# A change to a kernel

A Trainium2 kernel in raw Bass. Each change is traced through the code before it is run; then its result is given, and at the end why.

## The inputs

From the reference program:

~~~python
D_MODEL = 1024
BATCH = 1
SEQ = 256
DEPTH = 1
DEC_BATCH = 8
DEC_SEQ = 8
PAST_LEN = 2048
PAGE_SIZE = 128
HEAD_DIM = 64
MIX_WIDTH = D_MODEL
CONV_CH = MIX_WIDTH // 4
CONV_K = 31
NSA_HEADS = MIX_WIDTH // 2 // HEAD_DIM
NSA_KV_HEADS = max(1, NSA_HEADS // 4)
GQA_GROUP = NSA_HEADS // NSA_KV_HEADS
CMP_BLOCK = 64
SEL_BLOCK = 64
N_SEL = 16
WINDOW = 512
Q_BLOCK = 64
FORCE_SCORE = 1e4
RET_HEADS = MIX_WIDTH // 4 // HEAD_DIM
RET_CHUNK = 128
N_EXPERTS = 32
TOP_K = 4
D_FF = D_MODEL
SWIGLU_LIMIT = 7.0
SWIGLU_ALPHA = 1.702
MOE_BLOCK = 128
PLE_DIM = 256
DEEPNORM_ALPHA = (2 * DEPTH) ** 0.25
DEEPNORM_BETA = (8 * DEPTH) ** -0.25
LN_EPS = 1e-5
NEG_INF = -1e30
TINY = 1e-30
COL_CONV = 2 * CONV_CH
COL_Q = NSA_HEADS * HEAD_DIM
COL_KV = 6 * NSA_KV_HEADS * HEAD_DIM
COL_GATE = 3 * NSA_HEADS
COL_RET = 4 * RET_HEADS * HEAD_DIM
IN_COLS = COL_CONV + COL_Q + COL_KV + COL_GATE + COL_RET
kernel_name = 'hybrid_conv_nsa_retention_moe_decoder_step'
~~~

The reference program's inputs, by name, type and shape:

~~~text
x_prompt: float32 [1, 256, 1024]
x_sample: float32 [8, 8, 1024]
p_prompt: float32 [1, 1, 256, 256]
p_sample: float32 [1, 8, 8, 256]
cache_nsa_kv: float32 [1, 160, 128, 4, 2, 64]
cache_win_kv: float32 [1, 8, 512, 2, 2, 64]
state_ret: float32 [1, 8, 4, 64, 64]
state_conv: float32 [1, 8, 30, 256]
page_table: int32 [8, 16]
w_in: float32 [1, 1024, 2840]
w_out: float32 [1, 1024, 1024]
conv_w: float32 [1, 31, 256]
conv_b: float32 [1, 256]
conv_ln_g: float32 [1, 256]
conv_ln_b: float32 [1, 256]
ret_norm_g: float32 [1, 256]
ln1_g: float32 [1, 1024]
ln1_b: float32 [1, 1024]
w_router: float32 [1, 1024, 32]
b_router: float32 [1, 32]
w_up: float32 [1, 32, 1024, 2048]
b_up: float32 [1, 32, 2048]
w_down: float32 [1, 32, 1024, 1024]
b_down: float32 [1, 32, 1024]
w_ple: float32 [1, 256, 1024]
w_plg: float32 [1, 1024, 1024]
ln2_g: float32 [1, 1024]
ln2_b: float32 [1, 1024]
~~~

## The kernel

This version passes the check below. Parts that the changes do not touch are left out, as marked.

~~~python
import math
F = 4
D, NPR, NB, TS = 1024, 256, 8, 8
NSM = NB * TS
NT = NPR + NSM
KT = D // 128
HD, HEADS, KV, GQ = 64, 8, 2, 4
PAST, PAGE = 2048, 128
NPG = PAST // PAGE
WIN = 512
RH, CC, CK = 4, 256, 31
NE, TOPK, FF, PLE = 32, 4, 1024, 256
CAP = 128
ROUNDS = -(-NT // CAP)
# ... lines 15 to 17 left out
MT = [128, 128, 64]
TQ, TCK, TSK, TWK, TRQ, TRK, TA, TG, TCV, TSV, TWV, TGATE, TRV, TRG = 0, 4, 5, 6, 7, 9, 11, 13, 15, 16, 17, 18, 19, 21
NTILE = 23
def const_layout():
# ... lines 22 to 26 left out
    for group in (sizes, late):
        at = 0
# ... lines 29 to 33 left out
def constants():
    import numpy as np
    lay, n, n_late, late = const_layout()
    early, retention = np.zeros((128, n), np.float32), np.zeros((128, n_late), np.float32)
# ... lines 38 to 48 left out
    b2, g, i, t = r // 64, r // 32 % 2, r // 8 % 4, r % 8
# ... lines 50 to 55 left out
    ds = q[None, :] - q[:, None]
# ... lines 57 to 74 left out
    for k in range(4):
        ok = (q[None, :] // 8 == (2 * k + b2)[:, None]) & ((q % 8)[None, :] <= t[:, None])
# ... lines 77 to 79 left out
    put("pick", np.stack([(q[:, None] == ((2 * k + b2) * 8 + t)[None, :]) * 1.0 for k in range(4)], 1))
# ... lines 81 to 89 left out
    return early, retention
def jobs():
# ... lines 92 to 118 left out
    out += [(w, m, c) for m in range(3) for c in range(2) for w in ("plg", "ple")]
    out += [("rank", m) for m in range(3)] + [("count",), ("GT",)]
    out += [("bd", m, c) for m in range(3) for c in range(2)]
    return {n: k for k, n in enumerate(out)}
def build(nc, A, O):
# ... lines 124 to 130 stand in the diff
    LAY, NCONST, NLATE, LATE = const_layout()
    TE, VE, SE, GE = nc.tensor, nc.vector, nc.scalar, nc.gpsimd
    ctx = ExitStack()
    with ctx:
        def sem(name):
# ... lines 136 to 142 stand in the diff
        top_i = ctx.enter_context(nc.sbuf_tensor("top_i", [128, 3, 8], u32))
        conv_w = ctx.enter_context(nc.sbuf_tensor("conv_w", [128, 2, CK + 1], f32))
        psum = ctx.enter_context(nc.psum_tensor("psum", [128, 8, 512], f32))
        def split(a, dims):
            if len(dims) == 1:
                return a
            names = "abcd"[:len(dims)]
# ... lines 150 to 177 stand in the diff
        def const(name, *dims):
            o, n = LAY[name]
            return split((late_sb if name in LATE else early_sb)[:, o:o + n], dims or (n,))
        ident, ones = const("ident"), const("ones")
        rc = Cut(R0, M0)
# ... lines 183 to 185 left out
        xT = Cut(M0, X0).take(KT, NT)
        mixT = Cut(M0, X0).take(KT, NT)
        hT = mixT
        xc = Cut(X0, SIZE)
        w_in = Cut(X0 + 3 * 1024, SIZE).take(4, KT, 128)
        win = xc.take(4, 2, 512)
        PT = xc.take(22, 128)
        assert xc.at <= X0 + 3072 + 4096
        xc.at = X0 + 3072 + 4096
        convP, convS, convY = xc.take(2, CK - 1 + NPR), xc.take(2, NB, CK - 1 + TS), xc.take(2, NT)
        vecs = xc.take(3, CC)
        cm, vcr = xc.take(NB, 2, 32), xc.take(2, 128)
        pc2 = Cut(X0, X0 + 3072 + 4096)
# ... lines 199 to 201 left out
        v_wide = Cut(X0, X0 + 2048).take(RH, NB, 64)
# ... lines 203 to 212 left out
        su = Cut(U0 + 11 * NT, C0)
        S, Qbd, Vnew = su.take(2688), su.take(NB, 64), su.take(128)
        ru = Cut(U0 + 11 * NT, C0)
# ... lines 216 to 218 left out
        conv_t = Cut(C0 - NPR, C0).take(NPR)
        assert ru.at <= C0 - NPR and su.at <= C0 - NPR
        acc = Cut(U0, C0).take(3, D)
        h = Cut(U0 + 3 * D, C0).take(3, D)
        ln = Cut(R0, M0).take(4, D)
        ec = Cut(X0, SIZE)
        wr, br, pT = ec.take(KT, NE), ec.take(NE), ec.take(2, NT)
        bup = ec.take(NE, 16)
        NI = ROUNDS * NE
        rank_all, gate_all = ec.take(3, NI + 8), ec.take(3, NI + 8)
        Mk, G = ec.take(3, NE), ec.take(3, NE)
        lg, etmp, top8, idxf, g4 = ec.take(NE), ec.take(NE), ec.take(8), ec.take(8), ec.take(8)
# ... lines 231 to 243 stand in the diff
        batch_means = sem("batch_means")
        conv_in, vec_in, wout_in, plg_in, ple_in = sem("conv_in"), sem("vec_in"), sem("wout_in"), sem("plg_in"), sem("ple_in")
        sin_in, xrow_in, ln1_in, ln2_in, moe_in = sem("sin_in"), sem("xrow_in"), sem("ln1_in"), sem("ln2_in"), sem("moe_in")
        vnew_in = sem("vnew_in")
        conv_e, conv_ready = sem("conv_e"), sem("conv_ready")
        gsig_ready, qbd_ready = sem("gsig_ready"), sem("qbd_ready")
        means_ready, cmp_max, cmp_exp, pcm_ready = sem("means_ready"), sem("cmp_max"), sem("cmp_exp"), sem("pcm_ready")
        pgc_ready = sem("pgc_ready")
        s_max, s_exp, s_fac, s_scaled = sem("s_max"), sem("s_exp"), sem("s_fac"), sem("s_scaled")
        pmean_ready, pc_max, pc_exp, pc_ready = sem("pmean_ready"), sem("pc_max"), sem("pc_exp"), sem("pc_ready")
        p_max, p_exp, p_fac, p_scaled = sem("p_max"), sem("p_exp"), sem("p_fac"), sem("p_scaled")
        kd_ready, qd_ready, rets_ready = sem("kd_ready"), sem("qd_ready"), sem("rets_ready")
        ret_e, ret_done, convn_in, conv_sig, mix_ready = sem("ret_e"), sem("ret_done"), sem("convn_in"), sem("conv_sig"), sem("mix_ready")
# ... lines 257 to 263 stand in the diff
        y_stored, var_ready, std_ready = sem("y_stored"), sem("var_ready"), sem("std_ready")
        y_ready, scattered, added, y_out = sem("y_ready"), sem("scattered"), sem("added"), sem("y_out")
        rows_out, states_out, wincopy_out, conv_out = sem("rows_out"), sem("states_out"), sem("wincopy_out"), sem("conv_out")
        dve_step, act_step, pool_step, dve_loop, dve_tail = sem("dve_step"), sem("act_step"), sem("pool_step"), sem("dve_loop"), sem("dve_tail")
        def bank(job):
            return JOB[job] % 8
        def ps(job):
            return psum[:, bank(job), :]
        def full(eng, job):
            eng.wait_ge(bank_full[bank(job)], JOB[job] // 8 + 1)
# ... lines 274 to 278 left out
        def steps(eng, s, start=0):
            n = [0]
            def seen(ins):
                n[0] += 1
                ins.then_inc(s, 1)
# ... lines 284 to 289 stand in the diff
        @block.sync
        def _(sp):
            sp.dma_start(page_ids[:, :], A["page_table"]).then_inc(ids_in, 16)
            page_regs = [sp.alloc_register(f"page{n}") for n in range(4)]
            def page_value(reg):
                return sp.snap(reg, min_val=0, max_val=A["pages"].shape[0] - 1)
            def page_loads(b, dst, part, here):
                with sp.Fori(0, NPG // 4) as k:
                    sp.load(page_regs, page_ids[0:1, bass.ds(k * 4 + b * NPG, 4)])
                    pages = [page_value(reg) for reg in page_regs]
                    for n, page in enumerate(pages):
                        sp.dma_start(dst[:, bass.ds(k * 1024 + n * 256, 256)],
                                     A["pages"][bass.ds(page, 1), :, part * 256:part * 256 + 256].rearrange("a p n -> (a p) n")).then_inc(here, 16)
            def cmp_load(b):
                if b >= 2:
                    sp.wait_ge(batch_means, b - 1)
                page_loads(b, cmp_slot[:, b % 2].rearrange("p a b c -> p (a b c)"), 0, cmp_here[b % 2])
            def sel_load(b):
                if b >= 4:
# ... lines 309 to 315 stand in the diff
            for b in (0, 1):
                cmp_load(b)
            for b in (0, 1):
                sel_load(b)
# ... lines 320 to 324 left out
            sp.dma_start(late_sb, A["late"]).then_inc(late_in, 16)
            sp.dma_start(s_in, A["state_ret"]).then_inc(sin_in, 16)
            sp.dma_start(w_ple, A["w_ple"]).then_inc(ple_in, 16)
# ... lines 328 to 330 left out
            sp.dma_start(w_out, A["w_out"]).then_inc(wout_in, 16)
            full(sp, ("o", 3))
            sp.dma_start(w_plg, A["w_plg"]).then_inc(plg_in, 16)
# ... lines 334 to 342 left out
            sp.dma_start(pT, A["pT"]).then_inc(moe_in, 16)
            sp.dma_start(bup, A["b_up"]).then_inc(moe_in, 16)
            sp.dma_start(bdn[0:NE, :], A["b_down"]).then_inc(moe_in, 16)
            up = A["w_up"].rearrange("e (k p) n -> e k p n", p=128)
# ... lines 347 to 382 stand in the diff
                return TE.matmul(out, lhsT, rhs, start=start, stop=stop, skip_group_check=True)
            def turn(out, in_):
                return TE.transpose(out, in_, ident[0:in_.shape[0], 0:in_.shape[0]])
            def close(ins, job):
                ins.then_inc(bank_full[bank(job)], 1)
            def tok(m):
                return slice(m * 128, m * 128 + MT[m])
            pe.wait_ge(x_in, 16)
            for j in range(NTILE):
# ... lines 392 to 394 left out
                for k in range(KT):
                    last = mm(ps(job)[:, 0:NT], w_in[:, j % 4, k], xT[:, k], k == 0, k == KT - 1)
# ... lines 397 to 411 left out
            for p in range(4):
                last = mm(ps(("gates",))[:, 24 * p:24 * p + 24], const("pick", 4, 128)[0:64, p], gsig[0:64, 2], True, True)
# ... lines 414 to 416 left out
            half = [slice(b2 * 64, b2 * 64 + 64) for b2 in range(2)]
            def sample_cmp(p):
                job = ("sc", p)
                open_bank(pe, job)
                for b2 in range(2):
                    last = mm(ps(job)[half[b2], 0:32], Qbd[:, 2 * p + b2], cm[:, 2 * p + b2, 0], True, True)
                close(last, job)
            def sample_values(p):
                job = ("vc", p)
                open_bank(pe, job)
                for b2 in range(2):
                    last = turn(ps(job)[0:32, b2 * 128:b2 * 128 + 128], cm[:, 2 * p + b2, 1])
                close(last, job)
            def sample_importance(p):
# ... lines 431 to 433 left out
                close(mm(ps(job)[:, 0:32], const("headsum"), pcm, True, True), job)
            def sample_scores(p):
                for c in range(6):
                    job = ("sw", p, c)
                    open_bank(pe, job)
                    for b2 in range(2):
                        b = 2 * p + b2
                        pe.wait_ge(sel_here[b % 4], 16 * 17 * (b // 4 + 1))
                        if c == 0:
                            last = mm(ps(job)[half[b2], :], Qbd[:, b], win[:, b % 4, 0], True, True)
                        elif c == 1:
                            mm(ps(job)[half[b2], 0:64], Qbd[:, b], uT[:, TWK, NPR:NT], True, True)
# ... lines 446 to 452 stand in the diff
                out = ps(job)[:, cols]
# ... lines 454 to 460 stand in the diff
            sample_cmp(0)
            sample_importance(0)
            sample_values(0)
            for p in range(4):
# ... lines 465 to 494 left out
            def prompt_scores(qi, hh):
                i, g = hh % 4, hh // 4
                gp = slice(g * 64, g * 64 + 64)
# ... lines 498 to 501 left out
                mm(ps(job)[:, 0:Kq], q, uT[gp, TSK, 0:Kq], True, True)
                close(mm(ps(job)[:, 256:256 + Kq], q, uT[gp, TWK, 0:Kq], True, True), job)
            for qi in range(2):
                for g in range(2):
                    job = ("pc", qi, g)
                    open_bank(pe, job)
                    gp = slice(g * 64, g * 64 + 64)
                    for i in range(4):
                        last = mm(ps(job)[:, 4 * i:4 * i + 4], uT[gp, TQ + i, qi * 128:qi * 128 + 128], cmp_p[gp, 0], True, True)
# ... lines 511 to 616 left out
            for m in range(3):
# ... lines 618 to 620 left out
                for k in range(4):
                    src = (convR if k < 2 else retR)[0:MT[m], m, (k % 2) * 128:(k % 2) * 128 + 128]
# ... lines 623 to 638 left out
            for m in range(3):
                for c in range(2):
                    job = ("hT", m, c)
                    open_bank(pe, job)
                    pe.wait_ge(h_ready, m + 1)
# ... lines 644 to 667 left out
            for m in range(3):
                job = ("rank", m)
                open_bank(pe, job)
                for j in range(m + 1):
                    w = const("lower") if j == m else ones
                    last = mm(ps(job)[0:MT[m], 0:NE], w[0:MT[j], 0:MT[m]], Mk[0:MT[j], j], j == 0, j == m)
# ... lines 674 to 676 left out
            for j in range(3):
                last = mm(ps(job)[:, 0:NE], ones[0:MT[j], :], Mk[0:MT[j], j], j == 0, j == 2)
# ... lines 679 to 681 left out
            for m in range(3):
                last = turn(ps(job)[0:NE, tok(m)], G[0:MT[m], m])
            close(last, job)
            freed(pe, ("GT",))
            for m in range(3):
                for c in range(2):
                    job = ("bd", m, c)
                    open_bank(pe, job)
                    close(mm(ps(job)[0:MT[m], :], GTs[0:NE, tok(m)], bdn[0:NE, c * 512:c * 512 + 512], True, True), job)
            for job in list(JOB)[-8:]:
                freed(pe, job)
            def gather(i1):
                pe.wait_ge(P_ready, i1)
                for k in range(KT):
                    if k == 4:
                        pe.wait_ge(PGT_ready, i1)
                    for m in range(3):
                        last = mm(psum[:, 6 + k // 4, (k % 4) * CAP:(k % 4 + 1) * CAP], h[0:MT[m], m, k * 128:k * 128 + 128],
                                  P[0:MT[m], m], m == 0, m == 2)
                last.then_inc(gathered, 1)
            def scatter(i):
                pe.wait_ge(y_ready, i + 1)
                pe.wait_ge(PGT_ready, i + 1)
                for n in range(6):
# ... lines 706 to 708 left out
                    mm(psum[:, 6 + c, :], PGT[0:CAP, m * 128:m * 128 + 128], y[0:CAP, c * 512:c * 512 + 512], True, True)\
                        .then_inc(scattered, 1)
            gather(1)
            n_ready = items_ready
            pe.wait_ge(n_ready, 1)
            n_items = pe.value_load(items_i[0:1, 0:1], min_val=NE, max_val=NI)
            with pe.Fori(0, ROUNDS) as r:
                with pe.If(n_items > r * NE):
# ... lines 717 to 730 stand in the diff
                        for m in range(3):
                            last = turn(psum[:, 7, tok(m)], PG[0:MT[m], m])
                        last.then_inc(PG_turned, 1)
                        pe.wait_ge(hu_ready, i * 4 + 4)
                        for half_ in range(2):
                            for s in range(2):
                                for j in range(4 * half_, 4 * half_ + 4):
                                    cols = hu[:, 2 * j * 128 + s:2 * (j + 1) * 128:2]
# ... lines 739 to 754 stand in the diff
            seen = steps(act, act_step)
            def root(n, v):
                act.wait_ge(var_ready, n + 1)
                SE.activation(v, v, ACT.Sqrt).then_inc(std_ready, 1)
            def take(job, *pairs):
                full(act, job)
                for dst, src in pairs:
                    last = SE.activation(dst, src, ACT.Copy)
                last.then_inc(bank_free[bank(job)], 1)
# ... lines 764 to 772 left out
            for j in range(NTILE):
                full(act, ("proj", j))
                scale = 0.125 if j in (TQ, TQ + 1, TQ + 2, TQ + 3, TRK, TRK + 1) else 1.0
                SE.activation(uT[:, j], ps(("proj", j))[:, 0:NT], ACT.Copy, scale=scale).then_inc(bank_free[bank(("proj", j))], 1)
# ... lines 777 to 780 left out
            SE.activation(uT[:, TG:TG + 2], uT[:, TG:TG + 2], ACT.Sigmoid).then_inc(conv_e, 1)
            for m in range(3):
# ... lines 783 to 787 left out
                SE.activation(gsig[0:M, m], gateR[0:M, m], ACT.Sigmoid).then_inc(gsig_ready, 1)
# ... lines 789 to 792 left out
            act.dma_start(Vnew[0:64], kvR[0:64, 2, 5]).then_inc(vnew_in, 16)
            act.dma_start(Vnew[64:128], kvR[0:64, 2, 3]).then_inc(vnew_in, 16)
            def exp_s(p, n):
                a, b = ((0, 576), (576, 2688))[n]
                act.wait_ge(s_max, 2 * p + n + 1)
                SE.activation(S[:, a:b], S[:, a:b], ACT.Exp, bias=nmx[:, n + 1:n + 2],
                              accum_out=sums[:, n + 1:n + 2]).then_inc(s_exp, 1)
            def scale_s(p, n):
                a, b = ((0, 576), (576, 2688))[n]
                act.wait_ge(s_fac, 2 * p + n + 1)
                SE.activation(S[:, a:b], S[:, a:b], ACT.Copy, scale=fac[:, n + 1:n + 2]).then_inc(s_scaled, 1)
            for p in range(4):
                exp_s(p, 0)
                act.wait_ge(cmp_max, p + 1)
                SE.activation(st, st, ACT.Exp, bias=nmx[:, 0:1], accum_out=sums[:, 0:1]).then_inc(cmp_exp, 1)
# ... lines 808 to 818 left out
            SE.activation(pcs, pcs, ACT.Exp).then_inc(pc_exp, 1)
            def soften(m):
                Kq = 128 * (m // 8 + 1)
                for b2 in range(2):
                    act.wait_ge(p_max, 2 * m + b2 + 1)
                    SE.activation(Sp[:, m % 4, b2, 0:Kq], Sp[:, m % 4, b2, 0:Kq], ACT.Exp, bias=nmxp[:, m % 4, b2:b2 + 1],
                                  accum_out=sump[:, m % 4, b2:b2 + 1]).then_inc(p_exp, 1)
            def scale_p(m):
                act.wait_ge(p_fac, m + 1)
                Kq = 128 * (m // 8 + 1)
                for b2 in range(2):
                    last = SE.activation(Sp[:, m % 4, b2, 0:Kq], Sp[:, m % 4, b2, 0:Kq], ACT.Copy, scale=facp[:, m % 4, b2:b2 + 1])
# ... lines 831 to 845 left out
            SE.activation(sig[:, 0:2], rgR[:, 0:2], ACT.Sigmoid).then_inc(ret_e, 1)
            SE.activation(sig[0:64, 2], rgR[0:64, 2], ACT.Sigmoid).then_inc(ret_e, 1)
# ... lines 848 to 851 left out
            for m in range(3):
                act.wait_ge(convn_in, m + 1)
                M = MT[m]
                SE.activation(sig[0:M, m], convR[0:M, m], ACT.Sigmoid).then_inc(conv_sig, 1)
            for m in range(3):
                root(6 + m, rstd2[0:MT[m]])
            for m in range(3):
                M = MT[m]
                act.wait_ge(top_ready, m + 1)
                SE.activation(g4[0:M, 0:4], top8[0:M, 0:4], ACT.Exp, bias=r1[0:M, 0:1], accum_out=r1[0:M, 1:2]).then_inc(top_exp, 1)
            for m in range(3):
                M = MT[m]
                for c in range(2):
                    job = ("plg", m, c)
                    full(act, job)
                    if m or c:
                        freed(act, ("ple", m, 0) if c else ("ple", m - 1, 1))
# ... lines 869 to 875 stand in the diff
            with act.Fori(0, ROUNDS) as r:
# ... lines 877 to 893 stand in the diff
        @block.vector
        def _(dve):
            seen = steps(dve, dve_step)
            def take(job, *pairs):
                full(dve, job)
                for dst, src in pairs:
                    last = VE.tensor_copy(dst, src)
                last.then_inc(bank_free[bank(job)], 1)
                freed(dve, job)
# ... lines 903 to 908 left out
            def normed(seen, src, dst, n, width, mvt, stt, rs):
                for k in range(n):
                    w = width // n
                    seen(VE.bn_stats(stt[:, k], src[:, k * w:(k + 1) * w]))
                seen(VE.bn_aggr(mvt, stt[:, 0:n]))
                inverse_root(seen, rs, mvt[:, 1:2])
                seen(VE.tensor_scalar(dst, src, mvt[:, 0:1], rs, SUB, MUL))
# ... lines 916 to 918 left out
            def cache_means(b):
                dve.wait_ge(cmp_here[b % 2], 16 * NPG * (b // 2 + 1))
                for kind in range(2):
                    last = VE.tensor_reduce(cm[:, b, kind].rearrange("p (a b) -> p a b", b=2),
                                            cmp_slot[:, b % 2, :, kind].rearrange("p a (b s) -> p a b s", b=2), AX, ADD)
# ... lines 924 to 933 left out
            VE.tensor_tensor(convP[:, :, CK - 1:], uT[:, TA:TA + 2, 0:NPR], uT[:, TG:TG + 2, 0:NPR], MUL)
            for k in range(2):
                last = VE.tensor_tensor(convS[:, k, :, CK - 1:], uT[:, TA + k, NPR:NT].rearrange("p (b t) -> p b t", t=TS),
                                        uT[:, TG + k, NPR:NT].rearrange("p (b t) -> p b t", t=TS), MUL)
# ... lines 938 to 964 left out
            def add_bias(p):
                if p:
                    full(dve, ("pt", p - 1, 5))
                for c in range(6):
# ... lines 969 to 974 left out
                    else:
                        at = 640 + 512 * (c - 2)
# ... lines 977 to 1022 left out
            for p in range(4):
# ... lines 1024 to 1034 left out
                src = ps(("o", p))[:, 0:128].rearrange("p (b g i t) -> p b g i t", b=2, g=2, i=4)
# ... lines 1036 to 1076 left out
            VE.tensor_tensor(pcs, pcs, mc8.unsqueeze(2).to_broadcast([128, 16, 4]), SUB).then_inc(pc_max, 1)
# ... lines 1078 to 1199 left out
            dve.wait_ge(states_out, 32)
            for m in range(3):
# ... lines 1202 to 1210 left out
                VE.tensor_tensor(h[0:M, m], h[0:M, m], ln[0:M, 1], ADD).then_inc(h_ready, 1)
            dve.wait_ge(h_ready, 3)
# ... lines 1213 to 1219 left out
            for m in range(3):
                M, job = MT[m], ("router", m)
                full(dve, job)
                VE.tensor_tensor(lg[0:M], ps(job)[0:M, 0:NE], br[0:M], ADD).then_inc(bank_free[bank(job)], 1)
# ... lines 1224 to 1227 left out
                VE.tensor_scalar(r1[0:M, 0:1], top8[0:M, 0:1], -1.0, None, MUL).then_inc(top_ready, 1)
# ... lines 1229 to 1242 left out
            for m in range(3):
                M = MT[m]
                for c in range(2):
                    cols = slice(c * 512, c * 512 + 512)
                    freed(dve, ("plg", m, c))
                    s = sg[0:M, 0:512]
                    job = ("ple", m, c)
# ... lines 1250 to 1256 left out
            for m in range(3):
                M, job = MT[m], ("rank", m)
                full(dve, job)
                VE.scalar_tensor_tensor(out=lg[0:M], in0=ps(job)[0:M, 0:NE], scalar=1e4, in1=Mk[0:M, m], op0=ADD, op1=MUL)\
                    .then_inc(bank_free[bank(job)], 1)
                freed(dve, job)
                for r in range(ROUNDS):
                    VE.tensor_scalar(rank_all[0:M, m, r * NE:(r + 1) * NE], lg[0:M], -1e4 - CAP * r, None, ADD)
                    last = VE.tensor_copy(gate_all[0:M, m, r * NE:(r + 1) * NE], G[0:M, m])
# ... lines 1266 to 1268 left out
            VE.tensor_reduce(r1[:, 3:4], ps(job)[:, 0:NE], AX, MAXOP).then_inc(bank_free[bank(job)], 1)
            freed(dve, job)
            seen(VE.tensor_scalar(lg[:, 0:ROUNDS], const("iota")[:, 0:ROUNDS], float(CAP), r1[:, 3:4], MUL, ALU.is_lt))
            seen(VE.tensor_reduce(r1[:, 4:5], lg[:, 0:ROUNDS], AX, ADD))
            seen(VE.tensor_scalar(r1[:, 4:5], r1[:, 4:5], float(NE), None, MUL))
            VE.tensor_copy(items_i[0:1, 0:1], r1[0:1, 4:5]).then_inc(items_ready, 1)
            take(("GT",), (GTs[0:NE], ps(("GT",))[0:NE, 0:NT]))
# ... lines 1276 to 1283 left out
            def choose(seen, out, i, gated):
                for m in range(3):
                    M = MT[m]
                    if gated:
                        last = VE.tensor_scalar(out[0:M, m, 0:CAP], const("iota")[0:M], rank_all[0:M, m, bass.ds(i, 1)],
                                                gate_all[0:M, m, bass.ds(i, 1)], ALU.is_equal, MUL)
                    else:
                        last = VE.tensor_scalar(out[0:M, m], const("iota")[0:M], rank_all[0:M, m, bass.ds(i, 1)],
                                                None, ALU.is_equal)
                return last
# ... lines 1294 to 1299 stand in the diff
            def add_item(i, n):
                m, c = n // 2, n % 2
                dve.wait_ge(scattered, i * 6 + (n + 1))
                a = acc[0:MT[m], m, c * 512:c * 512 + 512]
                VE.tensor_tensor(a, a, psum[0:MT[m], 6 + c, :], ADD).then_inc(added, 1)
            with dve.Fori(0, ROUNDS) as r:
                with dve.If(n_items > r * NE):
                    with dve.Fori(0, NE) as e:
                        i = r * NE + e
                        lseen = steps(dve, dve_loop, i * LINKS)
# ... lines 1310 to 1317 stand in the diff
                            g_t, u_t = (psum[:, 2 * half_ + s, :].rearrange("p (j n) -> p j n", j=4) for s in range(2))
                            gate, up_, sg_ = gg[:, js], uu[:, js], act_sb[:, js]
                            dve.wait_ge(hu_turned, i * 2 + (half_ + 1))
                            lseen(VE.tensor_tensor(gate, g_t, bias[:, 0, js].unsqueeze(2).to_broadcast([128, 4, CAP]), ADD))
                            VE.tensor_scalar(gate, gate, LIMIT, None, ALU.min).then_inc(g_ready, 1)
                            lseen(VE.tensor_tensor(up_, u_t, bias[:, 1, js].unsqueeze(2).to_broadcast([128, 4, CAP]), ADD))
                            lseen(VE.tensor_scalar(up_, up_, LIMIT, -LIMIT, ALU.min, MAXOP))
# ... lines 1325 to 1330 stand in the diff
                add_item(n_items, n)
            tail = steps(dve, dve_tail)
            dve.wait_ge(added, n_items * 6 + 6)
            for m in range(3):
                M = MT[m]
                a = acc[0:M, m]
                normed(tail, a, a, 2, D, mv2[0:M], stats2[0:M], rstd2[0:M])
# ... lines 1338 to 1340 left out
        def _(pool):
# ... lines 1342 to 1346 left out
            for k in range(2):
                parts = [(convY[:, k, 0:NPR], conv_t, lambda t, k=k: convP[:, k, t:t + NPR]),
                         (convY[:, k, NPR:NT].rearrange("p (b t) -> p b t", t=TS),
                          conv_t[:, 0:NSM].rearrange("p (b t) -> p b t", t=TS), lambda t, k=k: convS[:, k, :, t:t + TS])]
                for dst, tmp, src in parts:
                    seen(GE.tensor_scalar(dst, src(0), conv_w[:, k, 0:1], conv_w[:, k, CK:CK + 1], MUL, ADD))
                    for t in range(1, CK):
                        seen(GE.tensor_scalar(tmp, src(t), conv_w[:, k, t:t + 1], None, MUL))
                        seen(GE.tensor_tensor(dst, dst, tmp, ADD))
            pool.dma_start(O["conv_p"], convP[:, :, NPR:NPR + CK - 1]).then_inc(conv_out, 16)
# ... lines 1357 to 1366 left out
                rows = kvR[b * TS:(b + 1) * TS, 2, 4:6].rearrange("p a b -> p (a b)")
                pool.dma_start(O["win_s"][b, WIN - TS:WIN], rows).then_inc(rows_out, 16)
            freed(pool, ("rS", 1))
            pool.dma_start(O["ret_p"], S2).then_inc(states_out, 16)
# ... lines 1371 to 1376 stand in the diff
            pool.wait_ge(conv_out, 48)
            pool.wait_ge(wincopy_out, 16)
            pool.wait_ge(rows_out, 16 * 13)
            pool.wait_ge(states_out, 32)
            pool.wait_ge(y_stored, 48)
    return nc
def lay_out(x):
# ... lines 1384 to 1386 left out
    rows = np.concatenate([a["x_prompt"].reshape(NPR, D), a["x_sample"].reshape(NSM, D)])
    pr = np.concatenate([a["p_prompt"].reshape(NPR, PLE), a["p_sample"].reshape(NSM, PLE)])
    w = a["w_in"][0]
    at = {}
    o = 0
    for name, n in (("a", 256), ("g", 256), ("q", 512), ("kv", 768), ("gate", 24), ("rq", 256), ("rk", 256), ("rv", 256), ("rg", 256)):
        at[name] = w[:, o:o + n]
        o += n
    q = at["q"].reshape(D, KV, GQ, HD)
    kv = at["kv"].reshape(D, 6, 128)
    cols = [q[:, :, i].reshape(D, 128) for i in range(4)] + [kv[:, 0], kv[:, 2], kv[:, 4]]
    cols += [at["rq"], at["rk"], at["a"], at["g"], kv[:, 1], kv[:, 3], kv[:, 5], at["gate"], np.zeros((D, 104), w.dtype), at["rv"], at["rg"]]
    cols = np.concatenate(cols, 1)
    assert cols.shape == (D, NTILE * 128)
    w_in = cols.reshape(KT, 128, NTILE, 128).transpose(2, 1, 0, 3)
# ... lines 1402 to 1407 left out
    wo = a["w_out"][0]
    att = wo[256:768].reshape(KV, GQ, HD, D).transpose(1, 0, 2, 3).reshape(512, D)
# ... lines 1410 to 1414 left out
    early, late = constants()
    cw = np.concatenate([a["conv_w"][0], a["conv_b"][0][None]])
    out = dict(
        xT=ktiles(c(rows.T)), pT=ktiles(c(pr.T)), x_rows=rows, w_in=w_in, pages=pages.reshape(len(cache), 128, 512),
        windows=windows, cache_win=wk.reshape(NB, WIN, 256), page_table=a["page_table"].reshape(1, -1),
        w_out=ktiles(wo), w_plg=ktiles(a["w_plg"][0]), w_ple=ktiles(a["w_ple"][0]), w_router=ktiles(a["w_router"][0]),
        b_router=spread(a["b_router"][0]), b_down=a["b_down"][0], w_up=a["w_up"][0], w_down=a["w_down"][0],
        b_up=a["b_up"][0].reshape(NE, 8, 128, 2).transpose(2, 0, 3, 1).reshape(128, NE, 16),
# ... lines 1423 to 1427 left out
        early=early, late=late)
# ... lines 1429 to 1431 left out
def kernel(**inputs):
# ... lines 1433 to 1438 left out
    A = {k: nc.dram_tensor(f"in_{k}", v.shape, mybir.dt.from_np(v.dtype), kind="ExternalInput").ap() for k, v in arrays.items()}
# ... lines 1440 to 1451 left out
~~~

## The check

Each version is built for the chip and then run in the instruction-level simulator with its race detector on. The run must end, and the outputs must be finite and agree with the reference within bounds. A version can fail by a data race, a semaphore race, a deadlock, NaN or inf, wrong values, a read of memory that it has not written, or a refusal by the build. The simulator fills memory that was never written with NaN and refuses most reads of bytes that still belong to an earlier tile. The race detector takes semaphore waits and drains, with what follows from them, as order. Queue order serves between TensorE's matmuls and transposes, except in the row-tile case below; on another engine it does not order a compute instruction's write after an earlier compute instruction's read, whatever the distance. It also counts as data races, when nothing orders them, two engines on one PSUM bank and 32-partition quadrant, reads included; two matmuls from different row tiles of one tiling mode into one bank and quadrant; and two Pool instructions in which different Q7 cores both read or both write the same 16 partitions, the cores being counted from each operand's start partition. A wait on an engine's compute instruction covers its earlier compute instructions. Most reads of SBUF or PSUM bytes last written under another tensor's name are refused, padding included.

## Change 1, to the kernel above

~~~diff
--- before.py
+++ after.py
@@ -124,7 +124,7 @@
     from contextlib import ExitStack
     import concourse.bass as bass
     from concourse import mybir
-    f32, i32, u32 = mybir.dt.float32, mybir.dt.int32, mybir.dt.uint32
+    f32, f32r, i32, u32 = mybir.dt.float32, mybir.dt.float32r, mybir.dt.int32, mybir.dt.uint32
     ALU, ACT, AX = mybir.AluOpType, mybir.ActivationFunctionType, mybir.AxisListType.X
     MUL, ADD, SUB, MAXOP = ALU.mult, ALU.add, ALU.subtract, ALU.max
     JOB = jobs()
@@ -136,7 +136,13 @@
             return ctx.enter_context(nc.semaphore(name))
         def many(name, n):
             return [sem(f"{name}{k}") for k in range(n)]
-        SIZE = 52960
+        SLOT = 2048
+        SIZE = 52960 - 8 * SLOT
+        with nc.sbuf_tensor("early", [128, 8 * SLOT], f32) as early_part:
+            pass
+        w_hi = ctx.enter_context(nc.sbuf_tensor("w_hi", [128, 3, SLOT], f32r))
+        w_lo = ctx.enter_context(nc.sbuf_tensor("w_lo", [128, 3, SLOT], f32r))
+        x_split = ctx.enter_context(nc.sbuf_tensor("x_split", [128, 4, 8 * CAP], f32r))
         arena = ctx.enter_context(nc.sbuf_tensor("arena", [128, SIZE], f32))
         page_ids = ctx.enter_context(nc.sbuf_tensor("page_ids", [1, NB * NPG], i32))
         items_i = ctx.enter_context(nc.sbuf_tensor("items_i", [1, 1], i32))
@@ -150,28 +156,28 @@
             return a.rearrange(f"p ({' '.join(names)}) -> p {' '.join(names)}",
                                **{x: d for x, d in zip(names, dims)})
         class Cut:
-            def __init__(self, at, end):
-                self.at, self.end = at, end
+            def __init__(self, at, end, of=None):
+                self.at, self.end, self.of = at, end, arena if of is None else of
             def take(self, *dims):
-                a = arena[:, self.at:self.at + math.prod(dims)]
+                a = self.of[:, self.at:self.at + math.prod(dims)]
                 self.at += math.prod(dims)
                 assert self.at <= self.end, (dims, self.at, self.end)
                 return split(a, dims)
-        SLOT = 2048
-        U0 = 12 * SLOT
+        U0 = 4 * SLOT
         C0 = U0 + NTILE * NT
         R0 = C0 + NCONST
         M0 = R0 + 3 * (768 + 24 + 768)
         X0 = M0 + KT * NT
-        wslot = Cut(0, U0).take(12, SLOT)
-        sel_slot = Cut(0, 8 * SLOT).take(4, NPG, 2, 128)
-        cmp_slot = Cut(8 * SLOT, U0).take(2, NPG, 2, 128)
-        w_out = Cut(0, 4 * SLOT).take(KT, D)
-        w_plg = Cut(4 * SLOT, 8 * SLOT).take(KT, D)
-        w_ple = Cut(8 * SLOT, 9 * SLOT).take(2, D)
-        late_sb = arena[:, 9 * SLOT:9 * SLOT + NLATE]
+        ec0 = Cut(0, 8 * SLOT, early_part)
+        slots01, slots23 = Cut(0, U0).take(2, NPG, 2, 128), ec0.take(2, NPG, 2, 128)
+        sel_slot = [slots01[:, 0], slots01[:, 1], slots23[:, 0], slots23[:, 1]]
+        cmp_slot = ec0.take(2, NPG, 2, 128)
+        w_out = Cut(0, U0).take(KT, D)
+        w_plg = Cut(0, 4 * SLOT, early_part).take(KT, D)
+        w_ple = Cut(4 * SLOT, 5 * SLOT, early_part).take(2, D)
+        late_sb = early_part[:, 5 * SLOT:5 * SLOT + NLATE]
         assert NLATE <= 2 * SLOT
-        retc = Cut(11 * SLOT, 12 * SLOT)
+        retc = Cut(7 * SLOT, 8 * SLOT, early_part)
         s_in, q_wide = retc.take(2, NB, 64), retc.take(2, NB, 64)
         uT = Cut(U0, C0).take(NTILE, NT)
         early_sb = arena[:, C0:C0 + NCONST]
@@ -231,13 +237,16 @@
         r1 = ec.take(8)
         stats2, mv2, rstd2 = ec.take(2, 6), ec.take(2), ec.take(1)
         P, PG, PGT = ec.take(3, CAP), ec.take(3, CAP), ec.take(384)
-        xg, hu, y = ec.take(KT, CAP), ec.take(2 * FF), ec.take(D)
+        hu, y = ec.take(2 * FF), ec.take(D)
         gg, uu = ec.take(8, CAP), ec.take(8, CAP)
         act_sb = Cut(U0 + 6 * D, C0).take(8, CAP)
+        chunk_in = [arena[:, k * SLOT:(k + 1) * SLOT] for k in range(4)] + [arena[:, R0:R0 + SLOT], arena[:, M0:M0 + SLOT]]
+        assert SLOT <= KT * NT and SLOT == 2 * D
         bdn = hu[:, 0:D]
         sg = hu[:, D:2 * D]
         GTs = y[:, 0:NT]
         assert ec.at <= SIZE
+        x_hi, x_lo, act_hi, act_lo = (x_split[:, k].rearrange("p (k n) -> p k n", k=8) for k in range(4))
         bank_full, bank_free = many("bank_full", 8), many("bank_free", 8)
         const_in, late_in, x_in, ids_in = sem("const_in"), sem("late_in"), sem("x_in"), sem("ids_in")
         w_in_here, cmp_here, sel_here = many("w_in_here", 4), many("cmp_here", 2), many("sel_here", 4)
@@ -257,7 +266,8 @@
         states_ready = sem("states_ready")
         h_ready, top_ready, top_exp, sig_e = sem("h_ready"), sem("top_ready"), sem("top_exp"), sem("sig_e")
         mask_ready, G_ready, items_ready, rank_ready = sem("mask_ready"), sem("G_ready"), sem("items_ready"), sem("rank_ready")
-        w_here, w_used = many("w_here", 12), many("w_used", 12)
+        w_here, hi_ready, lo_ready, lo_ready2, chunk_used = many("w_here", 6), sem("hi_ready"), sem("lo_ready"), sem("lo_ready2"), sem("chunk_used")
+        xlo_ready, act_hi_ready, act_lo_ready = sem("xlo_ready"), sem("act_hi_ready"), sem("act_lo_ready")
         P_ready, PG_ready, gathered, xg_ready = sem("P_ready"), sem("PG_ready"), sem("gathered"), sem("xg_ready")
         up_done, hu_ready, PG_turned, PGT_ready = sem("up_done"), sem("hu_ready"), sem("PG_turned"), sem("PGT_ready")
         hu_turned, g_ready, e_ready, act_ready = sem("hu_turned"), sem("g_ready"), sem("e_ready"), sem("act_ready")
@@ -284,6 +294,7 @@
                 eng.wait_ge(s, start + n[0])
             seen.count = n
             return seen
+        DVE_COLS = 3 * SLOT // 4
         CONV_STEPS = 2 * 2 * (1 + 2 * (CK - 1))
         NSLOPE = [-(2.0 ** -(hh + 1)) for hh in range(HEADS)]
         block = ctx.enter_context(nc.Block())
@@ -309,7 +320,7 @@
                     full(sp, ("o", (b - 4) // 2))
                 elif b == 3:
                     full(sp, ("proj", NTILE - 1))
-                page_loads(b, sel_slot[:, b % 4].rearrange("p a b c -> p (a b c)"), 1, sel_here[b % 4])
+                page_loads(b, sel_slot[b % 4].rearrange("p a b c -> p (a b c)"), 1, sel_here[b % 4])
                 sp.dma_start(win[:, b % 4], A["windows"][b]).then_inc(sel_here[b % 4], 16)
             sp.dma_start(early_sb, A["early"]).then_inc(const_in, 16)
             sp.wait_ge(ids_in, 16)
@@ -347,36 +358,33 @@
             down = A["w_down"].rearrange("e (k a p) n -> e k p a n", p=128, a=2)
             def weights(e, c):
                 if c < 8:
-                    src = up[e, c] if isinstance(e, int) else up[bass.ds(e, 1), c].rearrange("e p n -> (e p) n")
-                    return sp.dma_start(wslot[:, c], src).then_inc(w_here[c], 16)
-                dst = wslot[:, c].rearrange("p (a n) -> p a n", a=2)
-                src = down[e, c - 8] if isinstance(e, int) else down[bass.ds(e, 1), c - 8].rearrange("e p a n -> (e p) a n")
-                return sp.dma_start(dst, src).then_inc(w_here[c], 16)
+                    dst, src = chunk_in[c % 6], up[e, c] if isinstance(e, int) else up[bass.ds(e, 1), c].rearrange("e p n -> (e p) n")
+                else:
+                    dst = chunk_in[c % 6].rearrange("p (a n) -> p a n", a=2)
+                    src = down[e, c - 8] if isinstance(e, int) else down[bass.ds(e, 1), c - 8].rearrange("e p a n -> (e p) a n")
+                sp.dma_start(dst, src).then_inc(w_here[c % 6], 16)
             full(sp, ("wo", 2, 1))
             for c in range(4):
                 weights(0, c)
-            full(sp, ("plg", 2, 1))
-            for c in range(4, 8):
-                weights(0, c)
-            sp.wait_ge(states_out, 16 * 2)
+            sp.wait_ge(h_ready, 3)
+            weights(0, 4)
             full(sp, ("ple", 2, 1))
-            for c in range(8, 12):
-                weights(0, c)
-            def item_loads(i, e):
-                for c in range(12):
-                    if c == 7:
-                        sp.wait_ge(up_done, i * 4)
-                    else:
-                        sp.wait_ge(w_used[c], i)
-                    weights(e, c)
+            weights(0, 5)
+            def item_loads(i, e, e_next):
+                for c in range(6, 18):
+                    sp.wait_ge(lo_ready, i * 12 + (c + 1))
+                    sp.wait_ge(lo_ready2, i * 12 + (c + 1))
+                    weights(e if c < 12 else e_next, c % 12)
             sp.wait_ge(items_ready, 1)
             n_items = sp.value_load(items_i[0:1, 0:1], min_val=NE, max_val=NI)
-            with sp.Fori(1, NE) as e:
-                item_loads(e, e)
-            with sp.Fori(1, ROUNDS) as r:
+            with sp.Fori(0, ROUNDS) as r:
                 with sp.If(n_items > r * NE):
-                    with sp.Fori(0, NE) as e:
-                        item_loads(r * NE + e, e)
+                    with sp.Fori(0, NE - 1) as e:
+                        item_loads(r * NE + e, e, e + 1)
+                    item_loads(r * NE + (NE - 1), NE - 1, 0)
+            for c in (3, 4, 5):
+                sp.wait_ge(w_here[c], n_items * 32 + 16)
+            sp.wait_ge(y_stored, 16)
         @block.tensor
         def _(pe):
             def mm(out, lhsT, rhs, start, stop):
@@ -446,7 +454,7 @@
                             last = mm(ps(job)[half[b2], 64:128], Qbd[:, b], uT[:, TSK, NPR:NT], True, True)
                         else:
                             q = 4 * (c - 2)
-                            last = mm(ps(job)[half[b2], :], Qbd[:, b], sel_slot[:, b % 4, q:q + 4, 0], True, True)
+                            last = mm(ps(job)[half[b2], :], Qbd[:, b], sel_slot[b % 4][:, q:q + 4, 0], True, True)
                     close(last, job)
             def sample_output(p, b2):
                 job, cols, b = ("o", p), half[b2], 2 * p + b2
@@ -454,7 +462,7 @@
                 mm(out, vcr[0:32, b2], PT[0:32, 21, cols], True, False)
                 for t in range(21):
                     v = (win[:, b % 4, 1, t * 128:t * 128 + 128] if t < 4 else
-                         Vnew if t == 4 else sel_slot[:, b % 4, t - 5, 1])
+                         Vnew if t == 4 else sel_slot[b % 4][:, t - 5, 1])
                     last = mm(out, v, PT[:, t, cols], False, t == 20)
                 return last
             sample_scores(0)
@@ -717,14 +725,19 @@
                     with pe.Fori(0, NE) as e:
                         i = r * NE + e
                         pe.wait_ge(xg_ready, i + 1)
+                        pe.wait_ge(xlo_ready, i + 1)
                         for k in range(KT):
-                            pe.wait_ge(w_here[k], i * 16 + 16)
+                            pe.wait_ge(hi_ready, i * 12 + (k + 1))
+                            for n, x in [(n, x) for x in (x_hi, x_lo) for n in range(4)]:
+                                mm(psum[0:CAP, n, :], x[:, k], w_hi[:, k % 3, n * 512:n * 512 + 512], k == 0 and x is x_hi, False)
+                            pe.wait_ge(lo_ready, i * 12 + (k + 7))
                             for n in range(4):
-                                last = mm(psum[0:CAP, n, :], xg[:, k], wslot[:, k, n * 512:n * 512 + 512], k == 0, k == KT - 1)
-                                if k == KT - 1:
+                                if n == 3:
+                                    pe.wait_ge(lo_ready2, i * 12 + (k + 7))
+                                last = mm(psum[0:CAP, n, :], x_hi[:, k], w_lo[:, k % 3, n * 512:n * 512 + 512], False, k == KT - 1)
+                                if k == KT - 1 and n < 3:
                                     last.then_inc(up_done, 1)
-                            if k < KT - 1:
-                                last.then_inc(w_used[k], 1)
+                            last.then_inc(chunk_used, 1)
                         scatter(i)
                         pe.wait_ge(added, i * 6 + 6)
                         pe.wait_ge(PG_ready, i + 1)
@@ -739,16 +752,22 @@
                                     last = turn(psum[:, 2 * half_ + s, (j % 4) * CAP:(j % 4 + 1) * CAP], cols)
                             last.then_inc(hu_turned, 1)
                         gather(i + 2)
-                        for j in range(8):
-                            if j % 4 == 0:
-                                pe.wait_ge(act_ready, i * 2 + (j // 4 + 1))
-                            if j % 2 == 0:
-                                pe.wait_ge(w_here[8 + j // 2], i * 16 + 16)
-                            for c in range(2):
-                                at = (j % 2) * D + c * 512
-                                last = mm(psum[0:CAP, 4 + c, :], act_sb[:, j], wslot[:, 8 + j // 2, at:at + 512], j == 0, j == 7)
-                            if j % 2:
-                                last.then_inc(w_used[8 + j // 2], 1)
+                        for q in range(4):
+                            c12 = 8 + q
+                            if q % 2 == 0:
+                                pe.wait_ge(act_hi_ready, i * 2 + (q // 2 + 1))
+                                pe.wait_ge(act_lo_ready, i * 2 + (q // 2 + 1))
+                            pe.wait_ge(hi_ready, i * 12 + (c12 + 1))
+                            for a, c, x in [(a, c, x) for a in range(2) for x in (act_hi, act_lo) for c in range(2)]:
+                                mm(psum[0:CAP, 4 + c, :], x[:, 2 * q + a], w_hi[:, c12 % 3, a * D + c * 512:a * D + c * 512 + 512],
+                                   q == 0 and a == 0 and x is act_hi, False)
+                            pe.wait_ge(lo_ready, i * 12 + (c12 + 7))
+                            for a, c in ((0, 0), (0, 1), (1, 0), (1, 1)):
+                                if (a, c) == (1, 1):
+                                    pe.wait_ge(lo_ready2, i * 12 + (c12 + 7))
+                                last = mm(psum[0:CAP, 4 + c, :], act_hi[:, 2 * q + a],
+                                          w_lo[:, c12 % 3, a * D + c * 512:a * D + c * 512 + 512], False, q == 3 and a == 1)
+                            last.then_inc(chunk_used, 1)
             scatter(n_items)
         @block.scalar
         def _(act):
@@ -869,7 +888,15 @@
                     SE.activation(sg[0:M, 0:512], ps(job)[0:M], ACT.Sigmoid).then_inc(bank_free[bank(job)], 1)
             def gathered_copy(i1):
                 act.wait_ge(gathered, i1)
-                SE.activation(xg.rearrange("p (a k) n -> p a (k n)", a=2), psum[:, 6:8, :], ACT.Copy).then_inc(xg_ready, 1)
+                SE.activation(x_hi.rearrange("p (a k) n -> p a (k n)", a=2), psum[:, 6:8, :], ACT.Copy).then_inc(xg_ready, 1)
+            def high(i, c):
+                act.wait_ge(w_here[c % 6], i * 32 + (c // 6 * 16 + 16))
+                act.wait_ge(chunk_used, i * 12 + (c + 1))
+                SE.activation(w_hi[:, c % 3], chunk_in[c % 6], ACT.Copy).then_inc(hi_ready, 1)
+            act.wait_ge(states_out, 32)
+            full(act, ("ple", 2, 1))
+            for c in range(3):
+                high(0, c)
             gathered_copy(1)
             act.wait_ge(items_ready, 1)
             n_items = act.value_load(items_i[0:1, 0:1], min_val=NE, max_val=NI)
@@ -877,17 +904,29 @@
                 with act.If(n_items > r * NE):
                     with act.Fori(0, NE) as e:
                         i = r * NE + e
+                        for c in range(3, 10):
+                            high(i, c)
                         for n in range(4):
-                            act.wait_ge(up_done, i * 4 + (n + 1))
-                            SE.activation(hu[0:CAP, n * 512:n * 512 + 512], psum[0:CAP, n, :], ACT.Copy).then_inc(hu_ready, 1)
+                            if n < 3:
+                                act.wait_ge(up_done, i * 3 + (n + 1))
+                            else:
+                                act.wait_ge(chunk_used, i * 12 + (KT + 3))
+                            last = SE.activation(hu[0:CAP, n * 512:n * 512 + 512], psum[0:CAP, n, :], ACT.Copy)
+                            last.then_inc(hu_ready, 1)
+                        high(i, 10)
                         act.wait_ge(PG_turned, i + 1)
                         SE.activation(PGT[0:CAP, 0:NT], psum[0:CAP, 7, 0:NT], ACT.Copy).then_inc(PGT_ready, 1)
                         for half_ in range(2):
                             act.wait_ge(g_ready, i * 2 + (half_ + 1))
                             js = slice(4 * half_, 4 * half_ + 4)
                             SE.activation(act_sb[:, js], gg[:, js], ACT.Sigmoid, scale=SALPHA).then_inc(e_ready, 1)
+                        for half_ in range(2):
+                            act.wait_ge(act_ready, i * 2 + (half_ + 1))
+                            js = slice(4 * half_, 4 * half_ + 4)
+                            SE.activation(act_hi[:, js], act_sb[:, js], ACT.Copy).then_inc(act_hi_ready, 1)
                         gathered_copy(i + 2)
-                        act.wait_ge(w_used[11], i + 1)
+                        for c in range(11, 15):
+                            high(i, c)
                         SE.activation(y[0:CAP].rearrange("p (c n) -> p c n", c=2), psum[0:CAP, 4:6, :], ACT.Copy).then_inc(y_ready, 1)
             for m in range(3):
                 root(9 + m, rstd2[0:MT[m]])
@@ -1294,6 +1333,19 @@
             choose(seen, P, 0, False).then_inc(P_ready, 1)
             VE.memset(y[0:CAP], 0.0).then_inc(y_ready, 1)
             VE.memset(PGT[0:CAP], 0.0).then_inc(PGT_ready, 1)
+            VE.memset(r1[:, 6:7], 0.0).then_inc(chunk_used, 3)
+            VE.memset(r1[:, 7:8], 0.0).then_inc(lo_ready, 6)
+            def low(i, c):
+                dve.wait_ge(hi_ready, i * 12 + (c + 1))
+                VE.tensor_tensor(w_lo[:, c % 3, 0:DVE_COLS], chunk_in[c % 6][:, 0:DVE_COLS], w_hi[:, c % 3, 0:DVE_COLS].bitcast(f32), SUB)\
+                    .then_inc(lo_ready, 1)
+            def gathered_low(i1):
+                dve.wait_ge(xg_ready, i1)
+                VE.tensor_tensor(x_lo.rearrange("p (a k) n -> p a (k n)", a=2), psum[:, 6:8, :],
+                                 x_hi.rearrange("p (a k) n -> p a (k n)", a=2).bitcast(f32), SUB).then_inc(xlo_ready, 1)
+            for c in range(3):
+                low(0, c)
+            gathered_low(1)
             dve.wait_ge(items_ready, 1)
             n_items = dve.value_load(items_i[0:1, 0:1], min_val=NE, max_val=NI)
             LINKS = 8
@@ -1310,8 +1362,11 @@
                         dve.wait_ge(gathered, i + 1)
                         choose(lseen, PG, i, True).then_inc(PG_ready, 1)
                         choose(lseen, P, i + 1, False).then_inc(P_ready, 1)
+                        for c in range(3, 10):
+                            low(i, c)
                         for n in range(6):
                             add_item(i, n)
+                        low(i, 10)
                         bias = bup[:, bass.ds(e, 1)].rearrange("p a (s j) -> p (a s) j", s=2)
                         for half_ in range(2):
                             js = slice(4 * half_, 4 * half_ + 4)
@@ -1325,6 +1380,13 @@
                             lseen(VE.scalar_tensor_tensor(out=up_, in0=up_, scalar=1.0, in1=gate, op0=ADD, op1=MUL))
                             dve.wait_ge(e_ready, i * 2 + (half_ + 1))
                             VE.tensor_tensor(sg_, up_, sg_, MUL).then_inc(act_ready, 1)
+                        for half_ in range(2):
+                            js = slice(4 * half_, 4 * half_ + 4)
+                            dve.wait_ge(act_hi_ready, i * 2 + (half_ + 1))
+                            VE.tensor_tensor(act_lo[:, js], act_sb[:, js], act_hi[:, js].bitcast(f32), SUB).then_inc(act_lo_ready, 1)
+                        gathered_low(i + 2)
+                        for c in range(11, 15):
+                            low(i, c)
                         assert lseen.count[0] == LINKS
             dve.wait_ge(added, n_items * 6)
             for n in range(6):
@@ -1371,6 +1433,20 @@
             freed(pool, ("rS_s", 0))
             freed(pool, ("rS_s", 1))
             pool.dma_start(O["ret_s"], s_in).then_inc(states_out, 16)
+            GE.memset(conv_t[:, NPR - 1:NPR], 0.0).then_inc(lo_ready2, 6)
+            def low(i, c):
+                pool.wait_ge(hi_ready, i * 12 + (c + 1))
+                GE.tensor_tensor(w_lo[:, c % 3, DVE_COLS:], chunk_in[c % 6][:, DVE_COLS:], w_hi[:, c % 3, DVE_COLS:].bitcast(f32), SUB)\
+                    .then_inc(lo_ready2, 1)
+            for c in range(3):
+                low(0, c)
+            pool.wait_ge(items_ready, 1)
+            n_items = pool.value_load(items_i[0:1, 0:1], min_val=NE, max_val=NI)
+            with pool.Fori(0, ROUNDS) as r:
+                with pool.If(n_items > r * NE):
+                    with pool.Fori(0, NE) as e:
+                        for c in range(3, 15):
+                            low(r * NE + e, c)
             for m in range(3):
                 pool.wait_ge(y_out, m + 1)
                 pool.dma_start(O["y"][m * 128:m * 128 + MT[m]], acc[0:MT[m], m]).then_inc(y_stored, 16)
~~~

### Trace

1. Hunks in order.
- Adds `f32r`.
- `SIZE` shrinks by 8 slots. `early` is opened and closed, then `w_hi`, `w_lo` and `x_split` are allocated.
- `Cut` gains `of`, `U0` becomes 4 slots, and `sel_slot`, `cmp_slot`, `w_plg`, `w_ple`, `late_sb` and `retc` move to `early_part`.
- `xg` goes. `chunk_in` has six places, two of them at `R0` and `M0`.
- Semaphores: `w_here` has 6. `hi_ready`, `lo_ready`, `lo_ready2`, `chunk_used`, `xlo_ready`, `act_hi_ready` and `act_lo_ready` are new, and `w_used` goes.
- `DVE_COLS` is 1536.
- SP: new weight ring, plus final waits on `w_here` and `y_stored`.
- PE: three products per chunk, banks 0-3 for up and 4-5 for down.
- ACT: `high`, act_hi copies. DVE: two priming memsets, `low`, `gathered_low`, act_lo. Pool: one memset, its own `low` and loop.

2. Space and aliasing. `early` has 8*2048 = 16384 words. The three new tensors take 6144+6144+4096 = 16384, the same amount, so they can take the released bytes. The arena loses 16384 and `U0` drops by 16384, so later offsets keep their room, and the removal of `xg` frees 1024 words. The old overlaps survive: `w_out` lies on sel 0 and 1, `w_plg` on sel 2 and 3, and `w_ple`, late and `retc` on the cmp slots.

3. Who can still read `early` when `w_hi` is written? ACT runs `act.wait_ge(states_out, 32)` and `full(act, ("ple", 2, 1))` before `high(0, 0)`. The first covers the DMA out of `s_in`, the second all plg and ple matmuls and what they followed. DVE and Pool write `w_lo` only after `hi_ready`. Every new tensor is written under its own name before it is read. No stale read shows.

4. `chunk_in[4]` is `R0..R0+2048`, which is `ln[:,0:2]`. Its load follows `sp.wait_ge(h_ready, 3)`, signalled by the last add of `ln[0:M, 1]`. The tail's use of `ln` is left out, but the assert `SLOT == 2 * D` keeps rows 2 and 3 clear. `chunk_in[5]` covers 2048 of the 2560 words of `hT`, loaded after ple (2,1) is full. The Pool memset at `C0-1` lies past `act_sb`, which ends at U0+7168 against C0 = U0+7360.

5. The load ring. Chunk c of item i uses place c%6. Load c=6 at i=0 waits for both lo semaphores at 7. They start at 6, so 7 means chunk 0 is subtracted, and `low` itself follows `hi_ready`. Load c=17 waits for 18, chunk 11. In item 5, c=6 waits for 67 = 6+60+1. `high(i, c)` waits for `i*32 + (c//6*16+16)`: c=0 gives 16, c=6 gives 32, c=12 gives 48, the next item's first value. No second load on a semaphore is issued before the first was waited for. Totals are 32n+16 per place. ACT consumes places 0-2 at that value, and SP waits for places 3-5. Item n*NE+31 prefetches expert 0, and e+1 stays at most 31.

6. The `w_hi` ring. `high(i, c)` waits for `chunk_used >= i*12+c+1`. With the priming 3, c=3 needs 4, chunk 0 used. PE increments only after waiting for `lo_ready` and `lo_ready2`, so the DVE and Pool reads of `w_hi` are covered as well. Can PE's increments meet the waits 1 to 3 in place of the memset? PE's first follows `lo_ready` 7 from DVE, later than both memsets, so no.

7. Column split: DVE writes 0..1535, Pool 1536..2047. Up waits for `lo_ready2` at n == 3, down at (1,1), which starts at 1536. The halves match. `up_done` rises 3 per item, and bank 3 uses `chunk_used` i*12+11, which is chunk 7 used.

8. Deadlock walk for item 0. ACT's `high` 3..9 needs chunks 0..6 used. PE does these with DVE's `low` 3..9. Then the hu copies wait for chunk 7, whose hi and lo exist. `high(0,10)` needs 11, met. DVE passes add_item after scatter, then `low` 10. PE transposes, and gather(2) needs P_ready 2 and PGT_ready 2, both given earlier. Act_hi follows act_ready, act_lo follows act_hi. `high` 11 needs chunk 8 used, whose hi was made before. `high` 14 needs chunk 11 used, then y is copied. Pool follows hi_ready in order. Nothing cycles.

9. PSUM. Banks 6 and 7 are read by ACT's `gathered_copy`, then by DVE's `gathered_low` after `xg_ready`. Inside the loop PE waits for `xlo_ready`. The last `scatter(n_items)` does not. Is DVE's final read open? PE waited for `lo_ready` 12i+18, which is `low(i, 11)`, issued on DVE after `gathered_low(i + 2)`. A wait on that instruction covers the earlier one, which closes this. Banks 4 and 5 are read after `chunk_used` 12i+15 and rewritten after `y_ready`. Banks 0-3 are rewritten after act_hi_ready, behind DVE's reads.

10. `act_sb` is read by ACT (act_hi) and DVE (act_lo). The next sigmoid waits for `g_ready` from DVE, which follows both. `act_hi` and `x_hi` are rewritten only after PE and DVE readers are in the chain.

11. Legality. The f32r operands are written as f32r by ACT, DVE and Pool, and both sides of each matmul are f32r. Pool touches SBUF only. Each `start` falls once per bank: k == 0 with `x_hi`, and q == a == 0 with `act_hi`. hi*hi + lo*hi + hi*lo keeps precision. The priming increments of 3 and 6 are on compute instructions. The Trainium skill's overview gives 1 for compute semaphores; whether the builder refuses more does not show here.

12. The last new line: `sp.wait_ge(y_stored, 16)`. Who increments it? Pool runs `pool.dma_start(O["y"]...).then_inc(y_stored, 16)` for m = 0, 1, 2. Between them stands only `pool.wait_ge(y_out, m + 1)`, a DVE signal. DMA 1 is issued without any wait for DMA 0's completion. The Trainium skill's DMA page, on why a DMA increments its semaphore by 16, states that two DMAs in flight on one semaphore can fill a count between them, and that completion is not in issue order. So 16 can come from DMA 0, from DMA 1, or from parts of both. The one older wait, 48, takes the total and is safe. Nothing orders the later increments with SP's wait for 16.

13. Does the semantic harmlessness of that wait save it? SP reads nothing afterwards, so no value is wrong. The check, however, counts a wait that different increments can meet as a failure by itself. Every other printed DMA wait is for the total of what is in flight.

14. Weighing. Data order, ring counts, PSUM and space close. The one open place found is SP's partial wait on `y_stored`, independent of data. Smaller doubts are the increments above 1 and the use of `early_part` after release. The forecast is a semaphore race at `sp.wait_ge(y_stored, 16)`. The riskiest access otherwise, the final `scatter`, is closed by PE's wait for `lo_ready`.

Verdict before the run: it fails with a semaphore race (chance of passing: 45 in 100).

### Result

The version failed with a semaphore race.

~~~text
SemaphoreRace: Pool (I-6096) increments semaphore 205:y_stored from 16 to 32 and is not ordered after SP (I-6104)'s wait for it >= 16, which can be met by Pool (I-6094) (incremented it to 16) and also by this update: on hardware the wait may pass after either.
~~~

## Trying a fix

Step 12 found it: SP (I-6104) runs `sp.wait_ge(y_stored, 16)`, while Pool's three `y` DMAs (I-6094 takes 205:y_stored to 16, I-6096 from 16 to 32) need no completion between them. The wait has to ask for the total, 48, as Pool's own does.

~~~diff
--- before.py
+++ after.py
@@ -385,5 +385,5 @@
             for c in (3, 4, 5):
                 sp.wait_ge(w_here[c], n_items * 32 + 16)
-            sp.wait_ge(y_stored, 16)
+            sp.wait_ge(y_stored, 48)
         @block.tensor
         def _(pe):
~~~

Three DMAs of 16 give 48, so the SP wait counts every increment and no later one remains to race with it. All three come from Pool and none depends on SP after this wait, so no cycle arises. The other new final waits ask for `n_items * 32 + 16`, the total of each place. The remaining risk is a second fault behind this one, such as an access to `early_part` or a priming increment; the traced counts make that unlikely. Chance of passing: 88 in 100.

The patched version passed the check.

The run confirms that with 48 on SP no semaphore race is left and that no second fault stood behind it in this check; the patched version was not run on a chip. The patch cures the fault, because all three stores must finish before the wait passes. It gives up no part of the change, though SP now waits for the last store as Pool does. The try says that the wait has to ask for 48. That is too strict: no printed SP instruction follows, so deleting the wait should also remove the race.

## Why change 1 failed

An increment that a wait did not count is safe when it is ordered after the wait or after the increments that the wait counted. The second store is ordered after neither, and the message applies this rule. Before the change the one printed wait on `y_stored` was Pool's for the total of all three stores, so no increment was left over.

On a chip the SP wait might pass early, but no SP instruction follows it in the printed code, and Pool still waits for 48. A chip was not run.

The trace in hindsight. The forecast was right. Step 12 decided it, by asking who increments `y_stored` and finding three stores with no completion wait between them; step 13 rightly kept the harmless use apart from the checker's rule. The list in step 1 is loose: it says that `sel_slot` moves to `early_part`, but slots 0 and 1 stay in the arena as `slots01` and slots 2 and 3 move, as step 2 assumes. The recounts hold: 32n+16 per load place, 16384 words released and taken, and 12i+18 for `low(i, 11)`. The patched version keeps the increments of 3 and 6 and the use of `early_part` after release, so the build and the simulator accept both; that settles nothing about the chip. What step 4 says of the `ln` rows rested partly on left-out tail lines, and the patched version keeps them too.

To carry over. When a change adds a wait for at least a count, list every increment of that semaphore and what orders each against that wait. A partial count is sound only if each increment that it leaves out is ordered after the wait or after the increments that it counts, or cannot meet the wait in place of one of them. Otherwise add such an order, wait for the total, or drop a wait that nothing needs.
